# A change to a kernel

A Trainium2 kernel in Tile for eight cores. Each change is traced through the code before it is run; then its result is given, and at the end why.

## The inputs

From the reference program:

~~~python
D_MODEL = 1024
BATCH = 1
SEQ = 1024
DEPTH = 1
GRID_W = 64
HEAD_DIM = 64
A_HEADS = 8
A_KV = 2
B_HEADS = 8
B_KV = 2
Q_BLOCK = 128
WINDOW = 128
ROPE_THETA = 10000.0
N_BUCKETS = 32
MAX_DISTANCE = 128
PEER_HEADS = 8
PEER_NKEYS = 128
PEER_EXPERTS = PEER_NKEYS * PEER_NKEYS
PEER_TOPK = 16
PEER_DQ = 256
PEER_CHUNK = 128
EPS = 1e-6
NEG = -1e30
A_QW = A_HEADS * HEAD_DIM
A_KVW = A_KV * HEAD_DIM
B_QW = B_HEADS * HEAD_DIM
B_KVW = B_KV * HEAD_DIM
IN_WIDTHS = [A_QW, A_KVW, A_KVW, B_QW, B_KVW, B_KVW, D_MODEL, D_MODEL]
IN_WIDTH = sum(IN_WIDTHS)
IN_OFFSETS = [int(o) for o in np.cumsum(IN_WIDTHS)[:-1]]
kernel_name = "hybrid_gated_axial_window_peer"
_drawn_inputs = setup_float32
def setup_float32(seed: int = 0) -> dict:
    key = jax.random.key(0)
    ks = jax.random.split(key, 20)
    f32 = jnp.float32
    nrm = lambda k, shp, sc: jax.random.normal(k, shp, f32) * sc
    return {
        'x': nrm(ks[0], (BATCH, SEQ, D_MODEL), 1.0),
        'g_mix': 1.0 + nrm(ks[1], (DEPTH, D_MODEL), 0.02),
        'w_in': nrm(ks[2], (DEPTH, D_MODEL, IN_WIDTH), D_MODEL ** -0.5),
        'b_gate': nrm(ks[3], (DEPTH, 2 * D_MODEL), 0.02),
        'q_norm_g': 1.0 + nrm(ks[4], (DEPTH, HEAD_DIM), 0.02),
        'k_norm_g': 1.0 + nrm(ks[5], (DEPTH, HEAD_DIM), 0.02),
        'rel_bias': nrm(ks[6], (N_BUCKETS, B_HEADS), 0.1),
        'sink': nrm(ks[7], (DEPTH, B_HEADS), 0.5),
        'w_branch_a': nrm(ks[8], (DEPTH, A_QW, D_MODEL), A_QW ** -0.5),
        'w_branch_b': nrm(ks[9], (DEPTH, B_QW, D_MODEL), B_QW ** -0.5),
        'w_out': nrm(ks[10], (DEPTH, D_MODEL, D_MODEL), D_MODEL ** -0.5),
        'g_ffn': 1.0 + nrm(ks[11], (DEPTH, D_MODEL), 0.02),
        'peer_wq': nrm(ks[12], (DEPTH, D_MODEL, PEER_HEADS * PEER_DQ), D_MODEL ** -0.5),
        'peer_subkeys': nrm(ks[13], (DEPTH, PEER_HEADS, 2, PEER_NKEYS, PEER_DQ // 2), (PEER_DQ // 2) ** -0.5),
        'peer_u': nrm(ks[14], (DEPTH, PEER_EXPERTS, D_MODEL), D_MODEL ** -0.5),
        'peer_v': nrm(ks[15], (DEPTH, PEER_EXPERTS, D_MODEL), 0.5),
        'g_final': 1.0 + nrm(ks[16], (D_MODEL,), 0.02),
    }
def setup_float32(seed=0):
    import zlib
    import numpy as np
    out = dict(_drawn_inputs(seed))
    spreads = {}
    factors = {'g_mix': 3.773,
     'b_gate': 8.0,
     'q_norm_g': 8.0,
     'k_norm_g': 7.392,
     'sink': 8.0,
     'g_final': 8.184,
     'rel_bias': 2.791,
     'g_ffn': 4.904}
    for name, (base, spread) in spreads.items():
        noise = np.random.default_rng([zlib.crc32(name.encode()), seed]).standard_normal(out[name].shape)
        drawn = base * np.exp(spread * noise) if base else spread * noise
        out[name] = __import__('jax').numpy.asarray(drawn.astype(out[name].dtype))
    for name, factor in factors.items():
        out[name] = (out[name] * factor).astype(out[name].dtype)
    return out
def setup_inputs():
    return {k: jnp.asarray(v).astype(jnp.bfloat16) for k, v in setup_float32(0).items()}
~~~

## The kernel

This version passes the check below.

~~~python
import math
from contextlib import ExitStack
import ml_dtypes
import numpy as np
import concourse.bass as bass
from concourse import mybir
BF = mybir.dt.bfloat16
F16 = mybir.dt.float16
F32 = mybir.dt.float32
I32 = mybir.dt.int32
A = mybir.AluOpType
ACT = mybir.ActivationFunctionType
AX = mybir.AxisListType
PSUM = bass.MemoryType.PSUM
EPS = 1e-6
NEG = -1e30
GROUPS = [list(range(8))]
DELTA = 2.0 ** -6
G0 = 4
def input_shard_spec():
    C = ("core_a", "core_b", "hbm")
    return {
        "x": (None, C, None),
        "peer_u": (None, C, None),
        "peer_v": (None, C, None),
    }
def rope_tables():
    half = 16
    freqs = (10000.0 ** (-np.arange(half, dtype=np.float32) / half)).astype(np.float32)
    t = np.arange(1024)
    out = np.zeros((1024, 2, 2, 2, 16), np.float32)
    for ax, pos in enumerate((t // 64, t % 64)):
        ang = pos.astype(np.float32)[:, None] * freqs[None, :]
        c, s = np.cos(ang), np.sin(ang)
        out[:, 0, ax, 0], out[:, 0, ax, 1] = c, c
        out[:, 1, ax, 0], out[:, 1, ax, 1] = -s, s
    return out.reshape(1024, 128).astype(np.float32)
def bucket_table():
    rel = np.arange(512) - 255
    nbk, mx = 16, 8
    ret = np.where(rel > 0, nbk, 0)
    n = np.abs(rel)
    large = mx + (np.log(np.maximum(n, 1).astype(np.float32) / mx) / math.log(128 / mx) * (nbk - mx)).astype(np.int32)
    large = np.minimum(large, nbk - 1)
    b = ret + np.where(n < mx, n, large)
    tab = np.zeros((33, 512), np.float32)
    ok = n <= 128
    tab[b[ok], np.arange(512)[ok]] = 1.0
    tab[32, ~ok] = NEG
    return tab
def edge_table():
    e = np.zeros((8, 2), np.float32)
    e[0, 0] = NEG
    e[7, 1] = NEG
    return e
def kernel(tc, ins, outs):
    nc = tc.nc
    out = outs[0]
    V, S, P, T = nc.vector, nc.scalar, nc.gpsimd, nc.tensor
    Copy = ACT.Copy
    rope_d = nc.inline_tensor(rope_tables(), name="rope_tab")
    buck_d = nc.inline_tensor(bucket_table().astype(ml_dtypes.bfloat16), name="buck_tab")
    edge_d = nc.inline_tensor(edge_table(), name="edge_tab")
    pid_s = nc.sync.partition_id()
    pid_v = nc.vector.partition_id()
    def bcast(dst, src, n):
        with tc.collective(replica_groups=GROUPS, shared_outs=[dst], sems=1) as cc:
            (r,) = cc.sems
            kw = {"repeat": "R p f -> S p R f"} if n == "ag" else {"rearrange": "R p S f -> S p R f"}
            inc = cc.remote_dma_broadcast_einops(dst, src, remote_sem=r, **kw)
            cc.wait_inc(r, inc, acquire=[dst])
    es = ExitStack()
    pool = lambda name, **k: es.enter_context(tc.tile_pool(name=name, bufs=1, **k))
    cst = pool("cst")
    E_ = mybir.EngineType
    es.enter_context(tc.manual_schedule(engines={E_.PE, E_.DVE, E_.Activation, E_.SP}))
    pmm = es.enter_context(tc.tile_pool(name="pmm", bufs=1, space=PSUM))
    ptp = es.enter_context(tc.tile_pool(name="ptp", bufs=2, space=PSUM))
    pS = es.enter_context(tc.tile_pool(name="pS", bufs=2, space=PSUM))
    dram = es.enter_context(tc.tile_pool(name="dram", bufs=1, space=bass.MemoryType.DRAM))
    turn = [0]
    def mm(which=None):
        if which is None:
            which = turn[0] = 1 - turn[0]
        return pmm.tile([128, 512], F32, name="mm%d" % which)
    tp16 = lambda: ptp.tile([128, 8, 128], F16, name="tp")
    tpb = lambda: ptp.tile([128, 8, 128], BF, name="tp")
    tp32 = lambda: ptp.tile([128, 512], F32, name="tp")
    big = lambda: pS.tile([128, 1024], F32, name="S")
    xt = cst.tile([128, 1024], BF, name="xt")
    nc.sync.dma_start(out=xt[:], in_=ins["x"][0])
    gm = cst.tile([8, 128], BF, name="gm")
    nc.sync.dma_start(out=gm[:], in_=ins["g_mix"][0].rearrange("(k p) -> k p", p=128))
    gall = cst.tile([32, 128], BF, name="gall")
    epst = cst.tile([128, 1], F32, name="epst")
    V.memset(epst[:], EPS)
    st = cst.tile([128, 96], F32, name="st")
    def preload(func, src):
        S.activation(st[:, 90:91], src, func, bias=epst[:], scale=0.0)
    preload(ACT.Sqrt, epst[:])
    def eye(name, dt, base, pattern, cm):
        t = cst.tile([128, 128], dt, name=name)
        P.memset(t[:], 1.0)
        P.affine_select(out=t[:], in_=t[:], compare_op=A.is_equal, fill=0.0, base=base, pattern=pattern, channel_multiplier=cm)
        return t
    identb = eye("identb", BF, 0, [[-1, 128]], 1)
    onesb = cst.tile([128, 128], BF, name="onesb")
    P.memset(onesb[:], 1.0 / 1024)
    ident = eye("ident", F16, 0, [[-1, 128]], 1)
    flipb = eye("flipb", BF, -127, [[1, 128]], 1)
    iota = cst.tile([128, 128], I32, name="iota")
    P.iota(iota[:], pattern=[[1, 128]], base=0, channel_multiplier=0)
    iota4 = cst.tile([128, 128, 4], F16, name="iota4")
    P.iota(iota4[:], pattern=[[1, 128], [0, 4]], base=0, channel_multiplier=0, allow_small_or_imprecise_dtypes=True)
    hT = cst.tile([128, 8, 128], F32, name="hT")
    xT = cst.tile([128, 8, 128], BF, name="xT")
    gcol = cst.tile([128, 40], F32, name="gcol")
    xn2T = cst.tile([128, 8, 128], F16, name="xn2T")
    skT = cst.tile([128, 16, 128], BF, name="skT")
    utp = pool("utp")
    UT = utp.tile([128, 8, 2048], BF, name="UT", offset=0)
    xw = pool("xw")
    wqp = pool("wqp")
    ug = pool("ug")
    r1 = ExitStack()
    p1 = r1.enter_context(tc.tile_pool(name="p1", bufs=1))
    p2 = r1.enter_context(tc.tile_pool(name="p2", bufs=2))
    w0 = r1.enter_context(tc.tile_pool(name="w0", bufs=1))
    win = ins["w_in"][0].rearrange("(k p) n -> p k n", p=128)
    uv = ins["peer_u"][0].rearrange("(i j) d -> j i d", i=16)
    wkv = w0.tile([128, 8, 2, 256], BF, name="wkv", offset=0)
    nc.sync.dma_start(out=wkv[:, :, 0, :], in_=win[:, :, 512:768])
    nc.sync.dma_start(out=wkv[:, :, 1, :], in_=win[:, :, 1280:1536])
    rope = p1.tile([128, 2, 64], F32, name="rope")
    nc.sync.dma_start(out=rope[:], in_=rope_d[bass.ds(pid_s * 128, 128), :].rearrange("p (a b) -> p a b", a=2))
    edge = p1.tile([128, 2], F32, name="edge")
    gqk = p1.tile([128, 2, 64], BF, name="gqk")
    nc.sync.dma_start(out=gqk[:, 1, :], in_=ins["k_norm_g"][0].partition_broadcast(128))
    nc.sync.dma_start(out=gqk[:, 0, :], in_=ins["q_norm_g"][0].partition_broadcast(128))
    rb = p1.tile([33, 8], BF, name="rb")
    V.memset(rb[32:33, :], 1.0)
    buck = p1.tile([33, 512], BF, name="buck")
    sinkb = p1.tile([128, 8], BF, name="sinkb")
    def u_load(n, start=nc.sync.dma_start):
        ur = ug.tile([128, 4, 1024], BF, name="ur%d" % n, offset=8192 * (n % 2))
        start(out=ur[:], in_=uv[:, 4 * n:4 * n + 4, :])
        return ur
    wqa = w0.tile([128, 8, 512], BF, name="wqa", offset=8192)
    wqb = w0.tile([128, 8, 512], BF, name="wqb", offset=16384)
    nc.sync.dma_start(out=wqa[:], in_=win[:, :, 0:512])
    nc.sync.dma_start(out=wqb[:], in_=win[:, :, 768:1280])
    nc.sync.dma_start(out=rb[0:32, :], in_=ins["rel_bias"][:, :])
    nc.sync.dma_start(out=buck[:], in_=buck_d[:, :])
    nc.sync.dma_start(out=gall[0:8, :], in_=ins["g_ffn"][0].rearrange("(k p) -> k p", p=128))
    nc.sync.dma_start(out=gall[8:16, :], in_=ins["g_final"][:].rearrange("(k p) -> k p", p=128))
    nc.sync.dma_start(out=gall[16:32, :], in_=ins["b_gate"][0].rearrange("(k p) -> k p", p=128))
    nc.sync.dma_start(out=sinkb[:], in_=ins["sink"][0].partition_broadcast(128))
    nc.sync.dma_start(out=edge[:], in_=edge_d[bass.ds(pid_s, 1), :].to_broadcast([128, 2]))
    def after(dma, inst):
        tc.add_manual_dep(dma.ins, inst.ins.name, mybir.DependencyInfo(mybir.DependencyClass.Sync, mybir.DependencyReason.DATA))
    def transp(src_list, idn, mk):
        ps = mk()
        for i, s in enumerate(src_list):
            T.transpose(ps[:, i, :], s, idn[:])
        return ps[:, 0:len(src_list), :]
    cols = lambda t, n: [t[:, 128 * i:128 * i + 128] for i in range(n)]
    def rms_sq(sq, xg, src, g0, lo, hi):
        S.activation(sq[:, lo:hi, :], src, ACT.Square)
        V.tensor_tensor(xg[:, lo:hi, :], src, gcol[:, g0 + lo:g0 + hi].unsqueeze(2).to_broadcast([128, hi - lo, sq.shape[2]]), op=A.mult)
    def rms_out(sq, xg, dst, mk, ss, parts=1, fill=0):
        n = sq.shape[2]
        for k in range(8):
            T.matmul(ss, lhsT=onesb[:], rhs=sq[:, k, :], start=(k == 0), stop=(k == 7))
        rs = mk([128, n], F32, "rsT")
        S.activation(rs[:], ss, ACT.Sqrt, bias=epst[:])
        V.reciprocal(rs[:], rs[:])
        if fill:
            warm(fill, wps[:, 0:128])
        m = 8 // parts
        for e in range(parts):
            last = V.tensor_tensor(dst[:, m * e:m * e + m], xg[:, m * e:m * e + m], rs[:].unsqueeze(1).to_broadcast([128, m, n]), op=A.mult)
        return last
    def warm(n, ps):
        for _ in range(n):
            T.matmul(ps, lhsT=identb[:], rhs=identb[:], start=True, stop=True)
    mk1 = lambda shape, dt, name: p1.tile(shape, dt, name=name)
    wps = big()
    warm(8, wps[:, 0:128])
    xps = [transp(cols(xt[:, 512 * e:512 * e + 512], 4), identb, tpb) for e in range(2)]
    gps = pS.tile([128, 2048], BF, name="S")
    T.transpose(gps[:, 0:8], gm[:], identb[0:8, 0:8])
    warm(18, wps[:, 0:128])
    sq, xg = mk1([128, 8, 128], BF, "sqT"), mk1([128, 8, 128], F32, "xgT")
    V.tensor_copy(gcol[:, 0:8], gps[:, 0:8])
    S.activation(sq[:, 0:4, :], xps[0], ACT.Square)
    gbc = lambda lo: gcol[:, lo:lo + 4].unsqueeze(2).to_broadcast([128, 4, 128])
    V.tensor_tensor(xg[:, 4:8, :], xps[1], gbc(4), op=A.mult)
    S.activation(sq[:, 4:8, :], xps[1], ACT.Square)
    V.tensor_tensor(xg[:, 0:4, :], xps[0], gbc(0), op=A.mult)
    xnT = p1.tile([128, 8, 128], F16, name="xnT")
    rms_out(sq, xg, xnT[:], mk1, mm(0)[:, 0:128], 2, 22)
    for e in range(2):
        S.copy(xT[:, 4 * e:4 * e + 4, :], xps[e])
    def gained(idx, name, scale):
        gt = p1.tile([128, 2, 2, 2, 16], F32, name=name)
        g = gqk[:, idx, :].rearrange("p (a h c) -> p a h c", a=2, h=2)
        rv = rope[:].rearrange("p s (a h c) -> p s a h c", a=2, h=2)
        V.scalar_tensor_tensor(gt[:, 0], rv[:, 0], scale, g, op0=A.mult, op1=A.mult)
        for hh in range(2):
            V.scalar_tensor_tensor(gt[:, 1, :, hh, :], rv[:, 1, :, hh, :], scale, g[:, :, 1 - hh, :], op0=A.mult, op1=A.mult)
        return gt
    rk = gained(1, "rk", 1.0)
    rq = gained(0, "rq", 0.125)
    bgf = p1.tile([128, 16], F32, name="bgf")
    nsink = p1.tile([128, 8], F32, name="nsink")
    def norm_rope(ps, H, tab, out_ap, col, out_perm):
        W = 64 * H
        hd = lambda t: t.rearrange("p (h d) -> p h d", d=64)
        sq = p1.tile([128, 512], F32, name="sq")
        S.activation(sq[:, 0:W], ps, ACT.Square)
        V.reduce_sum(st[:, col:col + H], hd(sq[:, 0:W]), axis=AX.X)
        S.activation(st[:, col:col + H], st[:, col:col + H], ACT.Sqrt, bias=epst[:], scale=1.0 / 64)
        V.reciprocal(st[:, col + H:col + 2 * H], st[:, col:col + H])
        kn = p1.tile([128, 512], F32, name="kn")
        V.tensor_tensor(hd(kn[:, 0:W]), hd(ps), st[:, col + H:col + 2 * H].unsqueeze(2).to_broadcast([128, H, 64]), op=A.mult)
        t1 = p1.tile([128, 512], F32, name="t1")
        t2 = p1.tile([128, 512], F32, name="t2", tag="sq")
        V.tensor_tensor(hd(t1[:, 0:W]), hd(kn[:, 0:W]), tab[:, 0].rearrange("p a h c -> p (a h c)").unsqueeze(1).to_broadcast([128, H, 64]), op=A.mult)
        k5 = kn[:, 0:W].rearrange("p (h a b c) -> p h a b c", a=2, b=2, c=16)
        t5 = t2[:, 0:W].rearrange("p (h a b c) -> p h a b c", a=2, b=2, c=16)
        for hh in range(2):
            V.tensor_tensor(t5[:, :, :, hh, :], k5[:, :, :, 1 - hh, :], tab[:, 1, :, hh, :].unsqueeze(1).to_broadcast([128, H, 2, 16]), op=A.mult)
        f = (lambda t: t[:, 0:W].rearrange("p (g r d) -> p g r d", g=2, d=64)) if out_perm else (lambda t: hd(t[:, 0:W]))
        V.tensor_tensor(out_ap, f(t1), f(t2), op=A.add)
    def u_tile(i, evac):
        ps = transp([ur[i // 4][:, i % 4, 128 * k:128 * k + 128] for k in range(8)], identb, tpb)
        evac(UT[:, :, 128 * i:128 * i + 128], ps)
    kvp = p1.tile([128, 512], F16, name="kvp")
    every = p1.tile([128, 10, 512], F16, name="every")
    P.memset(every[:, 0, :], 0.0)
    P.memset(every[:, 9, :], 0.0)
    qaT = p1.tile([128, 8, 128], F16, name="qaT")
    qbT = p1.tile([128, 8, 128], F16, name="qbT")
    P.memset(qaT[:], 0.0)
    P.memset(qbT[:], 0.0)
    def proj(w, ps):
        for k in range(8):
            T.matmul(ps[:], lhsT=xnT[:, k, :], rhs=w(k), start=(k == 0), stop=(k == 7))
        return ps
    ps_kv = proj(lambda k: wkv[:, k].rearrange("p a b -> p (a b)"), mm(1))
    ps_qa = proj(lambda k: wqa[:, k], mm(0))
    kn16 = p1.tile([128, 2, 128], F16, name="kn16")
    norm_rope(ps_kv[:, 0:128], 2, rk, kn16[:, 0, :].rearrange("p (h d) -> p h d", d=64), 4, False)
    S.copy(kn16[:, 1, :], ps_kv[:, 256:384])
    S.copy(kvp[:, 128:256], ps_kv[:, 128:256])
    S.copy(kvp[:, 384:512], ps_kv[:, 384:512])
    kps = transp([kn16[:, 0, :], kn16[:, 1, :]], ident, tp16)
    kv_done = V.tensor_copy(kvp[:].rearrange("p (b a c) -> p b a c", b=2, a=2)[:, :, 0, :], kps)
    bcast(every[:, 1:9, :], kvp[:], "ag")
    def qsplit(dst, ps):
        V.tensor_copy(dst[0:64, 0:4, :], ps[0:64])
        V.tensor_copy(dst[64:128, 4:8, :], ps[64:128])
    qheads = lambda t: [t[:, r].rearrange("p g d -> p (g d)") for r in range(4)]
    qa16 = p1.tile([128, 4, 2, 64], F16, name="qa16")
    ps_qb = proj(lambda k: wqb[:, k], mm(1))
    norm_rope(ps_qa[:], 8, rq, qa16[:].rearrange("p r g d -> p g r d"), 8, True)
    preload(ACT.Exp, epst[:])
    tb = big()
    T.matmul(tb[0:8, 0:512], lhsT=rb[:], rhs=buck[:], start=True, stop=True)
    gps2_ = pS.tile([128, 2048], BF, name="S")
    T.transpose(gps2_[:, 0:32], gall[:], identb[0:32, 0:32])
    tbs = p1.tile([8, 512], BF, name="tbs")
    S.copy(tbs[:], tb[0:8, 0:512])
    S.copy(gcol[:, 8:40], gps2_[:, 0:32])
    qb16 = p1.tile([128, 4, 2, 64], F16, name="qb16")
    S.activation(qb16[:].rearrange("p r g d -> p g r d"), ps_qb[:].rearrange("p (g r d) -> p g r d", g=2, d=64), Copy, scale=0.125)
    V.tensor_scalar(bgf[:], gcol[:, 24:40], 0.5, None, op0=A.mult)
    V.tensor_scalar(nsink[:], sinkb[:], -1.0, None, op0=A.mult)
    warm(36, wps[:, 0:128])
    qsplit(qaT, transp(qheads(qa16), ident, tp16))
    tbd = dram.tile([8, 512], BF, name="tbd")
    nc.sync.dma_start(out=tbd[:], in_=tbs[:])
    bias = p1.tile([128, 8, 384], BF, name="bias")
    a0 = tbd[:]
    def later(**k):
        d = nc.sync.dma_start(**k)
        after(d, kv_done)
        return d
    def later_than(inst):
        def f(**k):
            after(nc.sync.dma_start(**k), inst)
        return f
    wg = []
    for c in range(4):
        w = wqp.tile([128, 8, 512], BF, name="wg%d" % c, offset=8192 * c)
        for hf in range(2):
            later(out=w[:, 4 * hf:4 * hf + 4, :], in_=win[:, 4 * hf:4 * hf + 4, 1536 + 512 * c:2048 + 512 * c])
        wg.append(w)
        if c == 0:
            ur = [u_load(0, later)]
            later(out=bias[:], in_=bass.AP(a0.tensor, a0.offset, [[1, 128], [512, 8], [1, 384]]))
    wab = w0.tile([128, 8, 1024], BF, name="wab", offset=8192)
    nc.sync.dma_start(out=wab[:, 0:4, :], in_=ins["w_branch_a"][0].rearrange("(k p) n -> p k n", p=128))
    nc.sync.dma_start(out=wab[:, 4:8, :], in_=ins["w_branch_b"][0].rearrange("(k p) n -> p k n", p=128))
    wout = xw.tile([128, 8, 1024], BF, name="wout", offset=0)
    nc.sync.dma_start(out=wout[:], in_=ins["w_out"][0].rearrange("(k p) n -> p k n", p=128))
    ur.append(u_load(1))
    ur.append(u_load(2))
    wqv = ins["peer_wq"][0].rearrange("(k p) n -> p k n", p=128)
    wq = wqp.tile([128, 8, 2048], BF, name="wq", offset=0)
    skr = w0.tile([128, 16, 128], BF, name="skr", offset=0)
    for c in range(4):
        nc.sync.dma_start(out=wq[:, :, 512 * c:512 * (c + 1)], in_=wqv[:, :, 512 * c:512 * (c + 1)])
        if c == 0:
            nc.sync.dma_start(out=skr[:], in_=ins["peer_subkeys"][0].rearrange("h c n d -> (h c n) d").rearrange("(p r) d -> p r d", r=16))
    o16 = p1.tile([128, 1024], F16, name="o16")
    zA, nmA = st[:, 32:40], st[:, 40:48]
    zB, nmB = st[:, 48:56], st[:, 56:64]
    gT = p1.tile([128, 16, 128], F16, name="gT")
    wb = p1.tile([128, 3, 256], F16, name="wb")
    OA = mm(0)
    OB = None
    sps, pes = {}, {}
    def qk(n):
        sp = sps[n] = big()
        if n < 8:
            for hf in range(2):
                T.matmul(sp[:, 512 * hf:512 * hf + 512], lhsT=qaT[:, n, :], rhs=every[:, 1 + 4 * hf:5 + 4 * hf, 0:128], start=True, stop=True)
            V.tensor_reduce(nmA[:, n:n + 1], sp[:], axis=AX.X, op=A.max, negate=True)
            return
        h0 = 2 * (n - 8)
        for e in range(2):
            T.matmul(sp[:, 512 * e:512 * e + 384], lhsT=qbT[:, h0 + e, :], rhs=wb[:, :, 0:128], start=True, stop=False)
            T.matmul(sp[:, 512 * e:512 * e + 384], lhsT=flipb[:], rhs=bias[:, h0 + e, :], start=False, stop=True)
        nm = nmB[:, h0:h0 + 2]
        V.tensor_reduce(nm, sp[:].rearrange("p (a b) -> p a b", a=2)[:, :, 0:384], axis=AX.X, op=A.max, negate=True)
        V.tensor_tensor(nm, nm, nsink[:, h0:h0 + 2], op=A.min)
    def ex(n):
        pe = pes[n] = p2.tile([128, 1024], F16, name="pe")
        if n < 8:
            S.activation(pe[:], sps[n][:], ACT.Exp, bias=nmA[:, n:n + 1], accum_out=zA[:, n:n + 1])
            return
        for e in range(2):
            h = 2 * (n - 8) + e
            S.activation(pe[:, 384 * e:384 * e + 384], sps[n][:, 512 * e:512 * e + 384], ACT.Exp, bias=nmB[:, h:h + 1], accum_out=zB[:, h:h + 1])
    def pt(n):
        m = 8 if n < 8 else 6
        pT = p2.tile([128, 8, 128], F16, name="pT")
        V.tensor_copy(pT[:, 0:m, :], transp(cols(pes[n], m), ident, tp16))
        return pT
    def pv(n, pT):
        if n < 8:
            for i in range(8):
                T.matmul(OA[:, 64 * n:64 * n + 64], lhsT=pT[:, i, :], rhs=every[:, 1 + i, 128 + 64 * (n // 4):192 + 64 * (n // 4)], start=(i == 0), stop=(i == 7))
            return
        for e in range(2):
            h = 2 * (n - 8) + e
            for i in range(3):
                T.matmul(OB[:, 64 * h:64 * h + 64], lhsT=pT[:, 3 * e + i, :], rhs=wb[:, i, 128 + 64 * (h // 4):192 + 64 * (h // 4)], start=(i == 0), stop=(i == 2))
    gps2 = {}
    def gates(c, q0):
        if q0 == 0:
            gps2[c] = mm(1)
        ps = gps2[c]
        for q in range(q0, q0 + 2):
            for k in range(8):
                T.matmul(ps[:, 128 * q:128 * q + 128], lhsT=wg[c][:, k, 128 * q:128 * q + 128], rhs=xnT[:, k, :], start=(k == 0), stop=(k == 7))
        for q in range(q0, q0 + 2):
            S.activation(gT[:, 4 * c + q, :], ps[:, 128 * q:128 * q + 128], ACT.Tanh, scale=0.5, bias=bgf[:, 4 * c + q:4 * c + q + 1])
    oT = p1.tile([128, 8, 128], F16, name="oT")
    mixT = p1.tile([128, 8, 128], F16, name="mixT")
    aT = p1.tile([128, 8, 128], F16, name="aT")
    def o_out(br, O, z):
        V.reciprocal(z, z)
        V.tensor_tensor(o16[:, 512 * br:512 * br + 512].rearrange("p (h d) -> p h d", d=64), O[:].rearrange("p (h d) -> p h d", d=64),
                        z.unsqueeze(2).to_broadcast([128, 8, 64]), op=A.mult)
    def o_T(br):
        V.tensor_copy(oT[:, 4 * br:4 * br + 4, :], transp([o16[:, 512 * br + 128 * i:512 * br + 128 * i + 128] for i in range(4)], ident, tp16))
    def branch(br, hf, ps, dst):
        for ct in range(4):
            for c in range(4):
                T.matmul(ps[:, 128 * ct:128 * ct + 128], lhsT=wab[:, 4 * br + c, 512 * hf + 128 * ct:512 * hf + 128 * ct + 128], rhs=oT[:, 4 * br + c, :], start=(c == 0), stop=(c == 3))
        q = slice(4 * hf, 4 * hf + 4)
        V.scalar_tensor_tensor(dst[:, q, :], gT[:, 8 * br + 4 * hf:8 * br + 4 * hf + 4, :], 1.0, ps.rearrange("p (a b) -> p a b", b=128), op0=A.add, op1=A.mult)
        if br:
            V.tensor_tensor(mixT[:, q, :], mixT[:, q, :], aT[:, q, :], op=A.add)
    es_ = st[:, 72:80]
    qk(0)
    qk(1)
    ex(0)
    qsplit(qbT, transp(qheads(qb16), ident, tp16))
    gates(0, 0)
    for n in range(12):
        pT = pt(n)
        if n < 11:
            ex(n + 1)
        if n == 3:
            V.tensor_copy(wb[:], every[:, bass.ds(pid_v, 3), 256:512])
        if n in (4, 5):
            sl = slice(256 * (n - 4), 256 * (n - 4) + 128)
            V.tensor_scalar(bias[:, :, sl], bias[:, :, sl], edge[:, n - 4:n - 3], None, op0=A.add)
        if n + 2 < 12:
            qk(n + 2)
        g = {0: 1, 2: 2, 3: 3, 4: 4, 5: 5, 6: 6, 7: 7}.get(n)
        if g:
            gates(g // 2, 2 * (g % 2))
        if n == 1:
            u_tile(0, S.copy)
            u_tile(1, S.copy)
        if n == 8:
            u_tile(2, S.copy)
        if n == 11:
            u_tile(3, S.copy)
        if n == 8:
            OB = mm(1)
            o_T(0)
        if n in (9, 10):
            branch(0, n - 9, mm(0)[:], aT)
        pv(n, pT)
        if n == 10:
            V.tensor_tensor(es_, nmB, nsink[:], op=A.subtract)
            S.activation(es_, es_, ACT.Exp)
            V.tensor_scalar(es_, es_, 2.0, None, op0=A.mult)
        if n == 7:
            V.tensor_scalar(zA, zA, 2.0, None, op0=A.mult)
            o_out(0, OA, zA)
    def sk_tile(hf):
        ps = transp([skr[:, 8 * hf + i, :] for i in range(8)], identb, tpb)
        S.copy(skT[:].rearrange("p c (n r) -> p c n r", r=16)[:, :, :, 8 * hf:8 * hf + 8], ps.rearrange("p r (c n) -> p c n r", c=16))
    V.scalar_tensor_tensor(zB, zB, 2.0, es_, op0=A.mult, op1=A.add)
    o_out(1, OB, zB)
    u_tile(4, S.copy)
    preload(ACT.Sqrt, st[:, 72:73])
    o_T(1)
    for hf in range(2):
        branch(1, hf, mm(hf)[:], mixT)
        if hf == 0:
            u_tile(5, S.copy)
    sq, xg = mk1([128, 8, 128], BF, "sqT"), mk1([128, 8, 128], F32, "xgT")
    hp = [big(), big()]
    for hf in range(2):
        T.matmul(hp[hf][:, 0:512], lhsT=identb[:], rhs=xT[:, 4 * hf:4 * hf + 4, :], start=True, stop=False)
    for half in range(2):
        for hf in range(2):
            for dt in range(4 * hf, 4 * hf + 4):
                for ct in range(4 * half, 4 * half + 4):
                    T.matmul(hp[hf][:, 128 * (dt % 4):128 * (dt % 4) + 128], lhsT=wout[:, ct, 128 * dt:128 * dt + 128], rhs=mixT[:, ct, :], start=False, stop=(ct == 7 and dt % 4 == 3))
            if half:
                q = slice(4 * hf, 4 * hf + 4)
                V.tensor_copy(hT[:, q, :], hp[hf][:, 0:512].rearrange("p (a b) -> p a b", b=128))
                S.activation(sq[:, q, :], hT[:, q, :], ACT.Square)
    u_tile(6, S.copy)
    V.tensor_tensor(xg[:], hT[:], gcol[:, 8:16].unsqueeze(2).to_broadcast([128, 8, 128]), op=A.mult)
    xn2_done = rms_out(sq, xg, xn2T[:], mk1, mm(0)[:, 0:128])
    sk_tile(0)
    sk_tile(1)
    u_tile(7, S.copy)
    u_tile(8, S.copy)
    xall = xw.tile([128, 8, 1024], F16, name="xall", offset=0)
    bcast(xall[:], xn2T[:].rearrange("p k t -> p (k t)"), "ag")
    ur.append(u_load(3, later_than(xn2_done)))
    r1.close()
    r2 = ExitStack()
    f1 = r2.enter_context(tc.tile_pool(name="f1", bufs=1))
    f2 = r2.enter_context(tc.tile_pool(name="f2", bufs=2))
    gr = r2.enter_context(tc.tile_pool(name="gr", bufs=1))
    qT = gr.tile([128, 16, 128], F16, name="qT", offset=16384)
    E = gr.tile([128, 16, 128], F32, name="E", offset=20480)
    M = gr.tile([128, 16, 16], F32, name="M", offset=28672)
    def q_proj(q4):
        ps = mm(q4 % 2)
        for c in range(4):
            ct = 4 * q4 + c
            for k in range(8):
                T.matmul(ps[:, 128 * c:128 * c + 128], lhsT=wq[:, k, 128 * ct:128 * ct + 128], rhs=xn2T[:, k, :], start=(k == 0), stop=(k == 7))
        S.copy(qT[:, 4 * q4:4 * q4 + 4, :].rearrange("p a b -> p (a b)"), ps[:])
    def score(q4):
        sc = tp32()
        for c in range(4):
            ct = 4 * q4 + c
            T.matmul(sc[:, 128 * c:128 * c + 128], lhsT=qT[:, ct, :], rhs=skT[:, ct, :], start=True, stop=True)
        V.scalar_tensor_tensor(E[:, 4 * q4:4 * q4 + 4, :].bitcast(I32), sc[:].rearrange("p (a b) -> p a b", b=128).bitcast(I32), -128,
                               iota[:].unsqueeze(1).to_broadcast([128, 4, 128]), op0=A.bitwise_and, op1=A.bitwise_or)
        for c0 in (0, 2):
            cs = [4 * q4 + c0, 4 * q4 + c0 + 1]
            e2 = [f2.tile([128, 128], F32, name="e2%d" % e) for e in range(2)]
            for e in range(2):
                V.max(M[:, cs[e], 0:8], E[:, cs[e], :])
            for e in range(2):
                V.match_replace(e2[e][:], M[:, cs[e], 0:8], E[:, cs[e], :], NEG)
            for e in range(2):
                V.max(M[:, cs[e], 8:16], e2[e][:])
    for q4 in range(4):
        q_proj(q4)
        if q4:
            score(q4 - 1)
    score(3)
    IX = gr.tile([128, 16, 16], I32, name="IX", offset=29696)
    V.tensor_scalar(IX[:], M[:].bitcast(I32), 127, None, op0=A.bitwise_and)
    Sx = gr.tile([128, 16, 16], F32, name="Sx", offset=30720)
    M4 = M[:].rearrange("p (h c) k -> p h c k", c=2)
    S4 = Sx[:].rearrange("p (h c) k -> p h c k", c=2)
    X4 = IX[:].rearrange("p (h c) k -> p h c k", c=2)
    V.tensor_scalar(X4[:, :, 0, :], X4[:, :, 0, :], 7, None, op0=A.logical_shift_left)
    V.scalar_tensor_tensor(S4[:, :, 0, :], M4[:, :, 0, :], -DELTA, M4[:, :, 0, 0:1].to_broadcast([128, 8, 16]), op0=A.add, op1=A.subtract)
    V.tensor_tensor(S4[:, :, 1, :], M4[:, :, 1, :], M4[:, :, 1, 0:1].to_broadcast([128, 8, 16]), op=A.subtract)
    D = f1.tile([128, 8, 50], F32, name="D")
    ID = f1.tile([128, 8, 50], I32, name="ID")
    off = 0
    for a0, na, nb in ((0, 1, 16), (1, 1, 8), (2, 1, 5), (3, 1, 4), (4, 1, 3), (5, 3, 2), (8, 8, 1)):
        if nb == 1:
            d, i_ = D[:, :, off:off + na], ID[:, :, off:off + na]
            s1, s2 = S4[:, :, 0, a0:a0 + na], S4[:, :, 1, 0:1].to_broadcast([128, 8, na])
            j1, j2 = X4[:, :, 0, a0:a0 + na], X4[:, :, 1, 0:1].to_broadcast([128, 8, na])
        elif na == 1:
            d, i_ = D[:, :, off:off + nb], ID[:, :, off:off + nb]
            s1, s2 = S4[:, :, 0, a0:a0 + 1].to_broadcast([128, 8, nb]), S4[:, :, 1, 0:nb]
            j1, j2 = X4[:, :, 0, a0:a0 + 1].to_broadcast([128, 8, nb]), X4[:, :, 1, 0:nb]
        else:
            d, i_ = [t[:, :, off:off + na * nb].rearrange("p h (a b) -> p h a b", b=nb) for t in (D, ID)]
            s1, j1 = [t[:, :, 0, a0:a0 + na].unsqueeze(3).to_broadcast([128, 8, na, nb]) for t in (S4, X4)]
            s2, j2 = [t[:, :, 1, 0:nb].unsqueeze(2).to_broadcast([128, 8, na, nb]) for t in (S4, X4)]
        V.tensor_tensor(d, s1, s2, op=A.add)
        V.tensor_tensor(i_, j1, j2, op=A.bitwise_or)
        off += na * nb
    V.scalar_tensor_tensor(D[:].bitcast(I32), D[:].bitcast(I32), -16384, ID[:], op0=A.bitwise_and, op1=A.bitwise_or)
    TK = f1.tile([128, 8, 16], F32, name="TK")
    d2 = f1.tile([128, 8, 50], F32, name="d2")
    for h in range(8):
        V.max(TK[:, h, 0:8], D[:, h, :])
    for h in range(8):
        V.match_replace(d2[:, h, :], TK[:, h, 0:8], D[:, h, :], NEG)
    for h in range(8):
        V.max(TK[:, h, 8:16], d2[:, h, :])
    TKi = TK[:].bitcast(I32)
    ii = f1.tile([128, 3, 128], I32, name="ii")
    V.tensor_scalar(ii[:, 0, :].rearrange("p (h k) -> p h k", k=16), TKi, 7, 127, op0=A.logical_shift_right, op1=A.bitwise_and)
    V.tensor_scalar(ii[:, 1, :].rearrange("p (h k) -> p h k", k=16), TKi, 127, None, op0=A.bitwise_and)
    V.tensor_scalar(ii[:, 2, :].rearrange("p (h k) -> p h k", k=16), TKi, -16384, None, op0=A.bitwise_and)
    ijg = f1.tile([128, 3, 128], F16, name="ijg")
    V.tensor_copy(ijg[:, 0:2, :], ii[:, 0:2, :])
    ge = f1.tile([128, 8, 16], F32, name="ge")
    gz = f1.tile([128, 8], F32, name="gz")
    ijT = f1.tile([128, 3, 128], F16, name="ijT")
    def expert_gates():
        S.activation(ge[:], ii[:, 2, :].bitcast(F32).rearrange("p (h k) -> p h k", k=16), ACT.Exp)
        V.reduce_sum(gz[:], ge[:], axis=AX.X)
        V.reciprocal(gz[:], gz[:])
        V.tensor_tensor(ijg[:, 2, :].rearrange("p (h k) -> p h k", k=16), ge[:], gz[:].unsqueeze(2).to_broadcast([128, 8, 16]), op=A.mult)
    Grecv = [gr.tile([128, 8, 512], F16, name="Grecv%d" % c, offset=8192 * c) for c in range(4)]
    Gloc = {}
    def one_hot(g):
        t0 = 16 * g
        oh = []
        for w in range(2):
            o = f2.tile([128, 4, 128, 4], F16, name="oh%d" % w)
            V.tensor_tensor(o[:], iota4[:].unsqueeze(1).to_broadcast([128, 4, 128, 4]),
                            ijT[:, w, t0:t0 + 16].rearrange("p (a b) -> p a b", b=4).unsqueeze(2).to_broadcast([128, 4, 128, 4]), op=A.is_equal)
            oh.append(o)
        V.tensor_tensor(oh[0][:], oh[0][:], ijT[:, 2, t0:t0 + 16].rearrange("p (a b) -> p a b", b=4).unsqueeze(2).to_broadcast([128, 4, 128, 4]), op=A.mult)
        return oh
    def g_quads(g, oh, half):
        c, s8 = g // 2, g % 2
        if s8 == 0 and half == 0:
            Gloc[c] = ug.tile([128, 128, 32], F16, name="Gloc%d" % c, offset=8192 * (c % 2))
        for a in range(2 * half, 2 * half + 2):
            gp = mm(a % 2)
            for b in range(4):
                T.matmul(gp[:, 128 * b:128 * b + 128], lhsT=oh[1][:, a, :, b], rhs=oh[0][:, a, :, b], start=True, stop=True)
            tl = 16 * s8 + 4 * a
            S.copy(Gloc[c][:, :, tl:tl + 4], gp[:].rearrange("p (t i) -> p i t", t=4))
        if s8 and half:
            bcast(Grecv[c][:], Gloc[c][:].rearrange("p (s i) t -> p s (i t)", s=8), "a2a")
    Vt = wqp.tile([128, 16, 1024], BF, name="Vt", offset=0)
    vv = ins["peer_v"][0].rearrange("(i j) d -> j i d", i=16)
    for c in range(4):
        nc.sync.dma_start(out=Vt[:, 4 * c:4 * c + 4, :], in_=vv[:, 4 * c:4 * c + 4, :])
    gA = [f1.tile([128, 4, 8, 128], F16, name="gA%d" % n) for n in range(4)]
    xav = xall[:].rearrange("p r (k t) -> p r k t", k=8)
    def w_mult(c, n):
        w = gA[n][:, :, :, 32 * c:32 * c + 32]
        V.tensor_tensor(w, w, Grecv[c][:].rearrange("p r (i t) -> p i r t", t=32)[:, 4 * n:4 * n + 4], op=A.mult)
    ohs = {}
    for i in range(16):
        ps = big()
        for th in range(2):
            for k in range(8):
                T.matmul(ps[:, 512 * th:512 * th + 512], lhsT=UT[:, k, 128 * i:128 * i + 128], rhs=xav[:, 4 * th:4 * th + 4, k, :], start=(k == 0), stop=(k == 7))
            if th:
                S.activation(gA[i // 4][:, i % 4].rearrange("p r t -> p (r t)"), ps[:], ACT.Gelu)
            if th == 1 and i == G0 - 1:
                V.tensor_copy(ijT[:], transp([ijg[:, k, :] for k in range(3)], ident, tp16))
                ohs[0] = one_hot(0)
                ohs[1] = one_hot(1)
            slot = 2 * (i - G0) + th - 1
            if 0 <= slot < 16:
                g_quads(slot // 2, ohs[slot // 2], slot % 2)
                if slot % 2 and slot // 2 + 2 < 8:
                    ohs[slot // 2 + 2] = one_hot(slot // 2 + 2)
        if i + 9 < 16:
            u_tile(i + 9, S.copy)
        if i == G0 - 2:
            expert_gates()
    for n in range(3):
        for c in range(3):
            w_mult(c, n)
    for c in range(3):
        w_mult(c, 3)
    for n in range(4):
        w_mult(3, n)
    preload(ACT.Sqrt, gA[3][:, 3, 7, 127:128])
    yrow = ug.tile([128, 1024], BF, name="yrow", offset=14336)
    yall = xw.tile([128, 8, 1024], BF, name="yall", offset=0)
    yrow4 = gr.tile([16, 1024], BF, name="yrow4", offset=16384)
    yall4 = gr.tile([16, 8, 1024], BF, name="yall4", offset=0)
    ov = out[0].rearrange("(r p) d -> p r d", r=8)
    def finish(c, rc, t0, n):
        pos = [6144 * (c % 2)]
        def mk(shape, dt, name):
            t = ug.tile(shape, dt, name="%s_f%d" % (name, c), offset=pos[0])
            pos[0] += 1024
            return t
        yb = big()
        yv = yb[:, 0:8 * n]
        for r in range(8):
            T.matmul(yv, lhsT=ident[:], rhs=rc[:, r].rearrange("p a t -> p (a t)"), start=(r == 0), stop=(r == 7))
        yT, sq, xg = mk([128, 8, n], F32, "yT"), mk([128, 8, n], BF, "sqT"), mk([128, 8, n], F32, "xgT")
        V.tensor_tensor(yT[:], yv.rearrange("p (a t) -> p a t", t=n), hT[:, :, t0:t0 + n], op=A.add)
        rms_sq(sq, xg, yT[:], 16, 0, 8)
        yield
        yo = mk([128, 8, n], BF, "yo")
        rms_out(sq, xg, yo[:], mk, yb[:, 512:512 + n])
        yield
        row, al = (yrow4[:], yall4[:]) if t0 == 112 else (yrow[t0:t0 + n], yall[t0:t0 + n])
        for hf in range(2):
            ps = tpb()
            for k in range(4):
                T.transpose(ps[0:n, k, :], yo[:, 4 * hf + k, :], identb[:])
            (V.tensor_copy if hf else S.copy)(row[:, 512 * hf:512 * hf + 512], ps[0:n, 0:4, :].rearrange("p a b -> p (a b)"))
        yield
        bcast(al, row, "ag")
        nc.sync.dma_start(out=ov[t0:t0 + n], in_=al)
        yield
    fin = None
    off = (0, 8192, 16384, 24576, 28672)
    for c, (t0, n) in enumerate(((0, 32), (32, 32), (64, 32), (96, 16), (112, 16))):
        part = utp.tile([128, 8, 8, n], F16, name="part%d" % c, offset=off[c])
        for dt in range(8):
            if fin is not None and dt in ((3, 5, 6) if n == 32 else (3, 5, 7)):
                next(fin)
            if fin is not None and dt == 7 and c < 4:
                next(fin)
            if dt % 2 == 0:
                ps = mm(dt // 2 % 2)
            e = dt % 2
            for i in range(16):
                T.matmul(ps[:, 8 * n * e:8 * n * e + 8 * n], lhsT=Vt[:, i, 128 * dt:128 * dt + 128], rhs=gA[i // 4][:, i % 4, :, t0:t0 + n], start=(i == 0), stop=(i == 15))
            if e:
                (V.tensor_copy if dt == 7 or dt == 3 else S.copy)(part[:, :, dt - 1:dt + 1, :].rearrange("p r a t -> p a r t"), ps[:, 0:16 * n].rearrange("p (a r t) -> p a r t", a=2, r=8))
        rc = utp.tile([128, 8, 8, n], F16, name="rc%d" % c, offset=off[c] + 128 * n)
        bcast(rc[:].rearrange("p r a t -> p r (a t)"), part[:].rearrange("p r a t -> p r (a t)"), "a2a")
        if c == 4:
            next(fin)
        fin = finish(c, rc, t0, n)
    warm(28, mm(0)[:, 0:128])
    next(fin)
    warm(8, mm(0)[:, 0:128])
    next(fin)
    warm(8, mm(0)[:, 0:128])
    next(fin)
    next(fin)
    r2.close()
    es.close()
~~~

## The check

Each version is built for the chip and then run in the instruction-level simulator with its race detector on. The run must end, and the outputs must be finite and agree with the reference within bounds. A version can fail by a data race, a semaphore race, a deadlock, NaN or inf, wrong values, a read of memory that it has not written, or a refusal by the build. The simulator fills memory that was never written with NaN and refuses most reads of bytes that still belong to an earlier tile. Tile gives a tile its slot at its first write; tiles of one tag take their slots in the order in which the code first writes them, while other ready work may be reordered; a deadlock over slots is found when the kernel is built.

## Change 1, to the kernel above

~~~diff
--- before.py
+++ after.py
@@ -91,7 +91,8 @@
     nc.sync.dma_start(out=xt[:], in_=ins["x"][0])
     gm = cst.tile([8, 128], BF, name="gm")
     nc.sync.dma_start(out=gm[:], in_=ins["g_mix"][0].rearrange("(k p) -> k p", p=128))
-    gall = cst.tile([32, 128], BF, name="gall")
+    gall = cst.tile([16, 128], BF, name="gall")
+    gvec = cst.tile([128, 2, 8], BF, name="gvec")
     epst = cst.tile([128, 1], F32, name="epst")
     V.memset(epst[:], EPS)
     st = cst.tile([128, 96], F32, name="st")
@@ -118,7 +119,7 @@
     xn2T = cst.tile([128, 8, 128], F16, name="xn2T")
     skT = cst.tile([128, 16, 128], BF, name="skT")
     utp = pool("utp")
-    UT = utp.tile([128, 8, 2048], BF, name="UT", offset=0)
+    UT = utp.tile([128, 4, 2048, 2], BF, name="UT", offset=0)
     xw = pool("xw")
     wqp = pool("wqp")
     ug = pool("ug")
@@ -127,7 +128,9 @@
     p2 = r1.enter_context(tc.tile_pool(name="p2", bufs=2))
     w0 = r1.enter_context(tc.tile_pool(name="w0", bufs=1))
     win = ins["w_in"][0].rearrange("(k p) n -> p k n", p=128)
-    uv = ins["peer_u"][0].rearrange("(i j) d -> j i d", i=16)
+    uv = ins["peer_u"][0].rearrange("(g j) (a d) -> a j g d", j=32, a=4)
+    def perm(t, k):
+        return t.rearrange("t (p k) -> t k p", k=8)[:, k]
     wkv = w0.tile([128, 8, 2, 256], BF, name="wkv", offset=0)
     nc.sync.dma_start(out=wkv[:, :, 0, :], in_=win[:, :, 512:768])
     nc.sync.dma_start(out=wkv[:, :, 1, :], in_=win[:, :, 1280:1536])
@@ -142,8 +145,9 @@
     buck = p1.tile([33, 512], BF, name="buck")
     sinkb = p1.tile([128, 8], BF, name="sinkb")
     def u_load(n, start=nc.sync.dma_start):
-        ur = ug.tile([128, 4, 1024], BF, name="ur%d" % n, offset=8192 * (n % 2))
-        start(out=ur[:], in_=uv[:, 4 * n:4 * n + 4, :])
+        ur = ug.tile([128, 16, 256], BF, name="ur%d" % n, offset=8192 * (n % 2))
+        for a in range(4):
+            start(out=ur[32 * a:32 * a + 32], in_=uv[a, :, 16 * n:16 * n + 16, :])
         return ur
     wqa = w0.tile([128, 8, 512], BF, name="wqa", offset=8192)
     wqb = w0.tile([128, 8, 512], BF, name="wqb", offset=16384)
@@ -151,9 +155,9 @@
     nc.sync.dma_start(out=wqb[:], in_=win[:, :, 768:1280])
     nc.sync.dma_start(out=rb[0:32, :], in_=ins["rel_bias"][:, :])
     nc.sync.dma_start(out=buck[:], in_=buck_d[:, :])
-    nc.sync.dma_start(out=gall[0:8, :], in_=ins["g_ffn"][0].rearrange("(k p) -> k p", p=128))
-    nc.sync.dma_start(out=gall[8:16, :], in_=ins["g_final"][:].rearrange("(k p) -> k p", p=128))
-    nc.sync.dma_start(out=gall[16:32, :], in_=ins["b_gate"][0].rearrange("(k p) -> k p", p=128))
+    nc.sync.dma_start(out=gvec[:, 0, :], in_=ins["g_ffn"][0].rearrange("(p k) -> p k", k=8))
+    nc.sync.dma_start(out=gvec[:, 1, :], in_=ins["g_final"][:].rearrange("(p k) -> p k", k=8))
+    nc.sync.dma_start(out=gall[:], in_=ins["b_gate"][0].rearrange("(k p) -> k p", p=128))
     nc.sync.dma_start(out=sinkb[:], in_=ins["sink"][0].partition_broadcast(128))
     nc.sync.dma_start(out=edge[:], in_=edge_d[bass.ds(pid_s, 1), :].to_broadcast([128, 2]))
     def after(dma, inst):
@@ -199,8 +203,6 @@
     V.tensor_tensor(xg[:, 0:4, :], xps[0], gbc(0), op=A.mult)
     xnT = p1.tile([128, 8, 128], F16, name="xnT")
     rms_out(sq, xg, xnT[:], mk1, mm(0)[:, 0:128], 2, 22)
-    for e in range(2):
-        S.copy(xT[:, 4 * e:4 * e + 4, :], xps[e])
     def gained(idx, name, scale):
         gt = p1.tile([128, 2, 2, 2, 16], F32, name=name)
         g = gqk[:, idx, :].rearrange("p (a h c) -> p a h c", a=2, h=2)
@@ -232,9 +234,10 @@
             V.tensor_tensor(t5[:, :, :, hh, :], k5[:, :, :, 1 - hh, :], tab[:, 1, :, hh, :].unsqueeze(1).to_broadcast([128, H, 2, 16]), op=A.mult)
         f = (lambda t: t[:, 0:W].rearrange("p (g r d) -> p g r d", g=2, d=64)) if out_perm else (lambda t: hd(t[:, 0:W]))
         V.tensor_tensor(out_ap, f(t1), f(t2), op=A.add)
-    def u_tile(i, evac):
-        ps = transp([ur[i // 4][:, i % 4, 128 * k:128 * k + 128] for k in range(8)], identb, tpb)
-        evac(UT[:, :, 128 * i:128 * i + 128], ps)
+    def u_tile(i):
+        src = ur[i // 4][:, 4 * (i % 4):4 * (i % 4) + 4, :].rearrange("p m d -> p (m d)").bitcast(I32)
+        dst = UT[:].rearrange("p b e r -> p (b e r)").bitcast(I32).rearrange("p (b t m j) -> p t m b j", b=4, t=16, m=4)
+        V.transpose(dst[:, i], src.rearrange("p (m i b) -> p m b i", m=4, b=4))
     kvp = p1.tile([128, 512], F16, name="kvp")
     every = p1.tile([128, 10, 512], F16, name="every")
     P.memset(every[:, 0, :], 0.0)
@@ -268,15 +271,18 @@
     tb = big()
     T.matmul(tb[0:8, 0:512], lhsT=rb[:], rhs=buck[:], start=True, stop=True)
     gps2_ = pS.tile([128, 2048], BF, name="S")
-    T.transpose(gps2_[:, 0:32], gall[:], identb[0:32, 0:32])
+    T.transpose(gps2_[:, 0:16], gall[:], identb[0:16, 0:16])
     tbs = p1.tile([8, 512], BF, name="tbs")
     S.copy(tbs[:], tb[0:8, 0:512])
-    S.copy(gcol[:, 8:40], gps2_[:, 0:32])
+    V.tensor_copy(gcol[:, 8:24], gvec[:].rearrange("p v k -> p (v k)"))
+    S.copy(gcol[:, 24:40], gps2_[:, 0:16])
     qb16 = p1.tile([128, 4, 2, 64], F16, name="qb16")
     S.activation(qb16[:].rearrange("p r g d -> p g r d"), ps_qb[:].rearrange("p (g r d) -> p g r d", g=2, d=64), Copy, scale=0.125)
     V.tensor_scalar(bgf[:], gcol[:, 24:40], 0.5, None, op0=A.mult)
     V.tensor_scalar(nsink[:], sinkb[:], -1.0, None, op0=A.mult)
-    warm(36, wps[:, 0:128])
+    for e in range(2):
+        S.copy(xT[:, 4 * e:4 * e + 4, :], transp([perm(xt[:], 4 * e + k) for k in range(4)], identb, tpb))
+    warm(24, wps[:, 0:128])
     qsplit(qaT, transp(qheads(qa16), ident, tp16))
     tbd = dram.tile([8, 512], BF, name="tbd")
     nc.sync.dma_start(out=tbd[:], in_=tbs[:])
@@ -297,16 +303,14 @@
             later(out=w[:, 4 * hf:4 * hf + 4, :], in_=win[:, 4 * hf:4 * hf + 4, 1536 + 512 * c:2048 + 512 * c])
         wg.append(w)
         if c == 0:
-            ur = [u_load(0, later)]
             later(out=bias[:], in_=bass.AP(a0.tensor, a0.offset, [[1, 128], [512, 8], [1, 384]]))
     wab = w0.tile([128, 8, 1024], BF, name="wab", offset=8192)
     nc.sync.dma_start(out=wab[:, 0:4, :], in_=ins["w_branch_a"][0].rearrange("(k p) n -> p k n", p=128))
     nc.sync.dma_start(out=wab[:, 4:8, :], in_=ins["w_branch_b"][0].rearrange("(k p) n -> p k n", p=128))
     wout = xw.tile([128, 8, 1024], BF, name="wout", offset=0)
     nc.sync.dma_start(out=wout[:], in_=ins["w_out"][0].rearrange("(k p) n -> p k n", p=128))
-    ur.append(u_load(1))
-    ur.append(u_load(2))
-    wqv = ins["peer_wq"][0].rearrange("(k p) n -> p k n", p=128)
+    ur = [u_load(0), u_load(1)]
+    wqv = ins["peer_wq"][0].rearrange("(p k) n -> p k n", k=8)
     wq = wqp.tile([128, 8, 2048], BF, name="wq", offset=0)
     skr = w0.tile([128, 16, 128], BF, name="skr", offset=0)
     for c in range(4):
@@ -404,13 +408,6 @@
         g = {0: 1, 2: 2, 3: 3, 4: 4, 5: 5, 6: 6, 7: 7}.get(n)
         if g:
             gates(g // 2, 2 * (g % 2))
-        if n == 1:
-            u_tile(0, S.copy)
-            u_tile(1, S.copy)
-        if n == 8:
-            u_tile(2, S.copy)
-        if n == 11:
-            u_tile(3, S.copy)
         if n == 8:
             OB = mm(1)
             o_T(0)
@@ -429,14 +426,18 @@
         S.copy(skT[:].rearrange("p c (n r) -> p c n r", r=16)[:, :, :, 8 * hf:8 * hf + 8], ps.rearrange("p r (c n) -> p c n r", c=16))
     V.scalar_tensor_tensor(zB, zB, 2.0, es_, op0=A.mult, op1=A.add)
     o_out(1, OB, zB)
-    u_tile(4, S.copy)
+    warm(10, mm(0)[:, 0:128])
     preload(ACT.Sqrt, st[:, 72:73])
     o_T(1)
+    u_tile(0)
+    u_tile(1)
     for hf in range(2):
         branch(1, hf, mm(hf)[:], mixT)
         if hf == 0:
-            u_tile(5, S.copy)
+            u_tile(2)
     sq, xg = mk1([128, 8, 128], BF, "sqT"), mk1([128, 8, 128], F32, "xgT")
+    for i in range(3, 7):
+        u_tile(i)
     hp = [big(), big()]
     for hf in range(2):
         T.matmul(hp[hf][:, 0:512], lhsT=identb[:], rhs=xT[:, 4 * hf:4 * hf + 4, :], start=True, stop=False)
@@ -444,21 +445,18 @@
         for hf in range(2):
             for dt in range(4 * hf, 4 * hf + 4):
                 for ct in range(4 * half, 4 * half + 4):
-                    T.matmul(hp[hf][:, 128 * (dt % 4):128 * (dt % 4) + 128], lhsT=wout[:, ct, 128 * dt:128 * dt + 128], rhs=mixT[:, ct, :], start=False, stop=(ct == 7 and dt % 4 == 3))
+                    T.matmul(hp[hf][:, 128 * (dt % 4):128 * (dt % 4) + 128], lhsT=perm(wout[:, ct], dt), rhs=mixT[:, ct, :], start=False, stop=(ct == 7 and dt % 4 == 3))
             if half:
                 q = slice(4 * hf, 4 * hf + 4)
                 V.tensor_copy(hT[:, q, :], hp[hf][:, 0:512].rearrange("p (a b) -> p a b", b=128))
                 S.activation(sq[:, q, :], hT[:, q, :], ACT.Square)
-    u_tile(6, S.copy)
     V.tensor_tensor(xg[:], hT[:], gcol[:, 8:16].unsqueeze(2).to_broadcast([128, 8, 128]), op=A.mult)
     xn2_done = rms_out(sq, xg, xn2T[:], mk1, mm(0)[:, 0:128])
     sk_tile(0)
     sk_tile(1)
-    u_tile(7, S.copy)
-    u_tile(8, S.copy)
+    u_tile(7)
     xall = xw.tile([128, 8, 1024], F16, name="xall", offset=0)
     bcast(xall[:], xn2T[:].rearrange("p k t -> p (k t)"), "ag")
-    ur.append(u_load(3, later_than(xn2_done)))
     r1.close()
     r2 = ExitStack()
     f1 = r2.enter_context(tc.tile_pool(name="f1", bufs=1))
@@ -473,7 +471,7 @@
             ct = 4 * q4 + c
             for k in range(8):
                 T.matmul(ps[:, 128 * c:128 * c + 128], lhsT=wq[:, k, 128 * ct:128 * ct + 128], rhs=xn2T[:, k, :], start=(k == 0), stop=(k == 7))
-        S.copy(qT[:, 4 * q4:4 * q4 + 4, :].rearrange("p a b -> p (a b)"), ps[:])
+        return S.copy(qT[:, 4 * q4:4 * q4 + 4, :].rearrange("p a b -> p (a b)"), ps[:])
     def score(q4):
         sc = tp32()
         for c in range(4):
@@ -491,7 +489,9 @@
             for e in range(2):
                 V.max(M[:, cs[e], 8:16], e2[e][:])
     for q4 in range(4):
-        q_proj(q4)
+        q_done = q_proj(q4)
+        if q4 < 2:
+            ur.append(u_load(2 + q4, later_than(q_done)))
         if q4:
             score(q4 - 1)
     score(3)
@@ -541,6 +541,8 @@
     V.tensor_copy(ijg[:, 0:2, :], ii[:, 0:2, :])
     ge = f1.tile([128, 8, 16], F32, name="ge")
     gz = f1.tile([128, 8], F32, name="gz")
+    u_tile(8)
+    u_tile(9)
     ijT = f1.tile([128, 3, 128], F16, name="ijT")
     def expert_gates():
         S.activation(ge[:], ii[:, 2, :].bitcast(F32).rearrange("p (h k) -> p h k", k=16), ACT.Exp)
@@ -585,20 +587,23 @@
         ps = big()
         for th in range(2):
             for k in range(8):
-                T.matmul(ps[:, 512 * th:512 * th + 512], lhsT=UT[:, k, 128 * i:128 * i + 128], rhs=xav[:, 4 * th:4 * th + 4, k, :], start=(k == 0), stop=(k == 7))
+                T.matmul(ps[:, 512 * th:512 * th + 512], lhsT=UT[:, k // 2, 128 * i:128 * i + 128, k % 2], rhs=xav[:, 4 * th:4 * th + 4, k, :], start=(k == 0), stop=(k == 7))
             if th:
                 S.activation(gA[i // 4][:, i % 4].rearrange("p r t -> p (r t)"), ps[:], ACT.Gelu)
             if th == 1 and i == G0 - 1:
                 V.tensor_copy(ijT[:], transp([ijg[:, k, :] for k in range(3)], ident, tp16))
                 ohs[0] = one_hot(0)
+                u_tile(10)
+                u_tile(11)
                 ohs[1] = one_hot(1)
             slot = 2 * (i - G0) + th - 1
             if 0 <= slot < 16:
                 g_quads(slot // 2, ohs[slot // 2], slot % 2)
                 if slot % 2 and slot // 2 + 2 < 8:
                     ohs[slot // 2 + 2] = one_hot(slot // 2 + 2)
-        if i + 9 < 16:
-            u_tile(i + 9, S.copy)
+        if 4 <= i < 6:
+            u_tile(2 * i + 4)
+            u_tile(2 * i + 5)
         if i == G0 - 2:
             expert_gates()
     for n in range(3):
@@ -636,7 +641,7 @@
             ps = tpb()
             for k in range(4):
                 T.transpose(ps[0:n, k, :], yo[:, 4 * hf + k, :], identb[:])
-            (V.tensor_copy if hf else S.copy)(row[:, 512 * hf:512 * hf + 512], ps[0:n, 0:4, :].rearrange("p a b -> p (a b)"))
+            (V.tensor_copy if hf else S.copy)(row.rearrange("t (p k) -> t p k", k=8)[:, :, 4 * hf:4 * hf + 4], ps[0:n, 0:4, :].rearrange("t k p -> t p k"))
         yield
         bcast(al, row, "ag")
         nc.sync.dma_start(out=ov[t0:t0 + n], in_=al)
@@ -654,7 +659,7 @@
                 ps = mm(dt // 2 % 2)
             e = dt % 2
             for i in range(16):
-                T.matmul(ps[:, 8 * n * e:8 * n * e + 8 * n], lhsT=Vt[:, i, 128 * dt:128 * dt + 128], rhs=gA[i // 4][:, i % 4, :, t0:t0 + n], start=(i == 0), stop=(i == 15))
+                T.matmul(ps[:, 8 * n * e:8 * n * e + 8 * n], lhsT=perm(Vt[:, i], dt), rhs=gA[i // 4][:, i % 4, :, t0:t0 + n], start=(i == 0), stop=(i == 15))
             if e:
                 (V.tensor_copy if dt == 7 or dt == 3 else S.copy)(part[:, :, dt - 1:dt + 1, :].rearrange("p r a t -> p a r t"), ps[:, 0:16 * n].rearrange("p (a r t) -> p a r t", a=2, r=8))
         rc = utp.tile([128, 8, 8, n], F16, name="rc%d" % c, offset=off[c] + 128 * n)
~~~

### Trace

1. The hunks, in order.
- `gall` shrinks to [16,128]; `gvec` [128,2,8] is new in `cst`.
- `UT` becomes [128,4,2048,2]; it stays 32768 B at offset 0.
- `uv` is re-viewed as `a j g d`; `perm` is new.
- `u_load` fills [128,16,256] with four 32-partition DMAs.
- `g_ffn` and `g_final` go to `gvec` as `(p k)`.
- The early `xT` copies leave. `u_tile` becomes a VectorE transpose, off tag `tp`.
- `gcol` is filled by two engines. `xT` comes from permuted transposes; warm 36 becomes 24.
- The `u_load` calls move; `peer_wq` is viewed `(p k)`.
- The u_tiles move; `warm(10, mm(0))` is added.
- `wout`, `Vt`, the UT operand and the output row are permuted or restrided.
- `q_proj` returns its copy, which gates loads 2 and 3.

2. Does `u_tile` put the right element in the right place?
- The shard has 2048 experts, so g runs to 64. `ur[n][32a+j, g', d] = u[32(16n+g')+j, 256a+d]`.
- For tile i, `src` has four g groups, 4*256 bf16 = 512 words. The word within a group is 4i'+b, so d = 8i'+2b+r.
- `p m b i` is [128,4,4,32], and each 32x32 block swaps j with i' within quadrant a.
- `dst` has 4*16*4*32 = 8192 words. Tile t, group m, column j is word b*2048+128t+32m+j.
- The result is UT[32a+i', b, 128t+32m+j, r] = u[128t+32m+j, 8(32a+i')+2b+r].
- With P = 32a+i' and k = 2b+r this is d = 8P+k. The reader `UT[:, k // 2, 128 * i:128 * i + 128, k % 2]` matches for t=0, 7 and 15.

3. Is that transpose legal and exact?
- It has one SBUF input, three free dims, equal shapes [128,4,4,32], 4-byte aligned words and a whole number of blocks. The Trainium skill, "VectorE: DVE Perf Modes", gives this engine 32x32 block transposes into SBUF, which is what is asked.
- That page also says integers convert through fp32 in arithmetic. Packed bf16 pairs exceed 2^24, so a converting path would corrupt them. The page puts TRANSPOSE in a block before the crossbar, which suggests movement, but the skill does not say that an I32 transpose is raw. This stays a residual doubt; the printed lines show no arithmetic.

4. Is every consumer of the contraction in the order 8p+k?
- `xT[p,k,t]` is x[t,8p+k] through `perm(xt[:], 4 * e + k)`.
- `perm(wout[:, ct], dt)` picks columns 8p+dt, so hp, hT and xn2T are permuted. The rows of `wout` stay `(k p)`, matching mixT, which was built from plain `wab` columns.
- gcol 8:24 holds gvec[p,v,k] = g[8p+k]. `rms_out` sums over all p and k, so order is immaterial.
- wq rows are `(p k)`, and xall carries xn2T's k.
- `perm(Vt[:, i], dt)` makes part and rc permuted, and they add to hT.
- The row write `(p k)` at 4*hf..4*hf+3 restores d = 8p+k.
- The first normalisation, `gm`, `w_in` and `b_gate` keep `(k p)`, and gcol 24:40 takes the 16 transposed columns of `gall`. No mismatch remains.

5. Is anything read before it is written?
- `gall` is filled whole by one 16-row DMA, and `identb[0:16, 0:16]` fits it.
- gcol 8:24 is written by VectorE and 24:40 by ScalarE, before bgf and xg read them.
- `xT` is written before the hp identity matmuls.
- `ur` is bound to two loads before u_tile(0). Loads 2 and 3 are appended at q4 = 0 and 1, before u_tile(8).

6. UT timing, run by hand.
- Tiles 0–7 are written before the q loop, 8 and 9 before the expert loop, 10 and 11 at i=3. At i=4 the pair is 12,13; at i=5 it is 14,15.
- The matmul of tile 10 comes at i=10 and that of tile 15 at i=15, so every write precedes its reader. A conservative overlap rule over the strided writes could only add waits in program order.

7. Slots in `ug`.
- ur is 16*256*2 = 8192 B. ur0/ur2 sit at 0, ur1/ur3 at 8192.
- Load 2 needs ur0 free (u_tile 3, before the residual matmuls). Load 3 needs ur1 free (u_tile 7, before the q loop). Both precede the loads in code.
- Gloc0 first appears at slot 0: i=4, th=1. ur2's last reader is u_tile(11) at i=3.
- Gloc1 comes at slot 4: i=6. ur3's last reader is u_tile(15) at i=5. Both are clear.

8. Can the SP queue cycle?
- Its order is wg, bias, wab, wout, ur0, ur1, wq with skr, then ur2, ur3, Vt. wq waits for the gate matmuls, none of which needs u.
- ur2 waits for the copy of q_proj(0), which needs wq chunk 0, issued earlier. ur3 waits for the copy of q_proj(1). Vt waits for q_proj(3), which needs no u.
- VectorE at u_tile(0) waits only for ur0. At u_tile(8) it waits for ur2, whose gates lie upstream. No cycle closes.

9. PSUM.
- xps are released by Square and the multiply; the removed copies only held them longer. The new xT tiles take the two `tp` slots after kps, and the qaT transposes wait for the first copy on ScalarE. That queue then holds only tbs, gcol and qb16 before it, whose PE producers are issued earlier.
- `wps` is still last used by `warm(24, ...)` before qk.
- `warm(10, mm(0)...)` follows the VectorE read of branch(0,1)'s mm(0). OB is in mm(1), another bank. branch(1,0) then takes mm0 after TensorE's own writes.

10. Space is close in the second phase, so bytes are added.
- cst 17956+32; UT 32768; xw 16384; wqp 32768; ug 16384.
- f1: 1600*3+512+1536+768+512+32+768+32768 = 41696. f2: 2048+16384 = 18432. gr 32768.
- The sum is 209188 against about 212,800, about 3.6 KB left. The growth is 32 B.

11. Does the output row race? ScalarE writes columns 8p+0..3 and VectorE 8p+4..7 of the same row. The bytes are disjoint, and any coarser view of the overlap by Tile would add order. `bcast(al, row, "ag")` reads after both. The PSUM sources are two `tpb` tiles, so two banks.

12. Are the strided operands legal? The weights step 8 elements (`wout`, `Vt`) or 2 (`UT`), with a single free dim of 128, and partitions come from dim 0. The xt transposes keep bf16 in and out. `later_than(q_done)` uses the `.ins` of a ScalarE copy, and each of the four DMAs gets the edge.

13. Weighing: the permutation is consistent throughout, and slot and queue orders close. The riskiest access is the I32 `V.transpose(dst[:, i], ...)`, whose placement is closed by `UT[:, k // 2, 128 * i:128 * i + 128, k % 2]`. What stays open is whether the builder accepts its shape and moves raw bits; a failure there would be a refusal or wrong values. The forecast is a pass.

Verdict before the run: it passes the check (chance of passing: 82 in 100).

### Result

The version passed the check.

## Why change 1 passed

A near version deadlocked:

~~~text
concourse.bass_interp.DeadlockException: Deadlock detected!
Tile Gloc0_1577 (needed by I-1583, InstTensorCopy from kernel.py::573) is waiting for a slot of tag 'offset=0 bytes=8192 bufs=1 align_bytes=32' of pool 'ug' (bufs=1); all of that tag's slots are held by ur2_1195.
Tile mm0_1600 (needed by I-1601, InstMatmult from kernel.py::571) is waiting for a slot of tag 'mm0' (without tag= or offset=, a tile's tag is its name) of pool 'pmm' (bufs=1); all of that tag's slots are held by mm0_1578.
[cut]
~~~

From that version to this one:

~~~diff
--- before.py
+++ after.py
@@ -594,4 +594,6 @@
                 V.tensor_copy(ijT[:], transp([ijg[:, k, :] for k in range(3)], ident, tp16))
                 ohs[0] = one_hot(0)
+                u_tile(10)
+                u_tile(11)
                 ohs[1] = one_hot(1)
             slot = 2 * (i - G0) + th - 1
@@ -600,6 +602,7 @@
                 if slot % 2 and slot // 2 + 2 < 8:
                     ohs[slot // 2 + 2] = one_hot(slot // 2 + 2)
-        if 4 <= i < 10:
-            u_tile(i + 6)
+        if 4 <= i < 6:
+            u_tile(2 * i + 4)
+            u_tile(2 * i + 5)
         if i == G0 - 2:
             expert_gates()
~~~

The near version broke at the handover of the `ug` slot from `ur2` to `Gloc0`. `Gloc0` is first written at i = 4, th = 1 (slot 0) by `S.copy(Gloc[c][:, :, tl:tl + 4], ...)`. The last reader of `ur2` is `u_tile(11)`; this version issues it at i = 3, between `ohs[0] = one_hot(0)` and `ohs[1] = one_hot(1)`.

The near version issued tile 11 by `u_tile(i + 6)`, at the end of i = 5. On VectorE that stands behind `one_hot(2)`, issued at i = 5, th = 0. Pool `f2` has two buffers, so `one_hot(2)` needs the buffers of `one_hot(0)`, whose last matmuls are in `g_quads(0, ..., 1)`. The message shows the rest: I-1601, an mm0 matmul, waits on `mm0_1578`, and I-1583, the copy into `Gloc0`, waits on `ur2_1195`. The numbers leave 1579 to 1582 for the four matmuls of `mm0_1578`, so I-1583 is its reader, and the next mm0 tile in the code is that of a = 2. The `oh` link is read from the code; the message is cut.

`Gloc1` is safe too: `u_tile(15)` comes at i = 5, `Gloc1` at i = 6 (slot 4), `one_hot(3)` at i = 6.

The rule, from the message and the code: under a manual schedule, the reader that frees a slot must not stand, on its engine, behind work that waits, directly or through other buffers, on the write of the slot's next tile.

The trace in hindsight. The forecast was right. Step 7 decided it: it put `u_tile(11)` at i=3 before `Gloc0` at i=4, and `u_tile(15)` at i=5 before `Gloc1` at i=6, and these recount. It did not mention the `oh` buffers through which the near version's cycle closes. Step 8 followed the SP queue, and VectorE only at `u_tile(0)` and `u_tile(8)`; it did not follow VectorE into the expert loop. Step 13 named the transpose as the riskiest access instead of this handover.

The byte sum of step 10 recounts to 209188, and the index map of step 2 holds. Step 9 is inexact where it says that ScalarE's queue holds only tbs, gcol and qb16 before the first `xT` copy: the Square and Sqrt of `norm_rope(ps_qa[:], ...)` and the Exp preload also stand there, and the Sqrt waits for VectorE. None of them needs `xT`, so its conclusion holds. 

Step 3 left a guess, whether an I32 transpose is accepted and moves raw bits. The pass settles it for the builder and simulator; the chip is not run.

To carry over. When a tile's last reader moves within a manually scheduled loop, find the first write of the tile that takes its slot, and check that on the reader's own engine nothing ahead of it waits, through another pool's buffers, on that write.
